# A change to a kernel

A Trainium2 kernel in raw Bass. Each change is traced through the code before it is run; then its result is given, and at the end why.

## The inputs

From the reference program:

~~~python
D_MODEL = 1024
BATCH = 1
SEQ = 256
DEPTH = 2
N_MEM = 256
D_MIX = D_MODEL
CONV_HEADS = 4
CONV_DIM = D_MIX // 4
CONV_WIDTH = 3
REC_HEADS = 4
REC_DIM = D_MIX // 2
REC_HEAD_DIM = REC_DIM // REC_HEADS
REC_EXPAND = 128
REC_FDIM = REC_HEADS * REC_EXPAND
CHUNK = 64
POOL_DIM = D_MIX - CONV_DIM - REC_DIM
POOL_WINDOWS = (2, 4, 8, 16)
POOL_GROUP = POOL_DIM // len(POOL_WINDOWS)
D_IN = 3 * CONV_DIM + 2 * REC_FDIM + 2 * REC_DIM + POOL_DIM
CA_HEADS = 4
CA_HEAD_DIM = D_MODEL // CA_HEADS
D_FF = 2816
ALPHA = (2.0 * DEPTH) ** 0.25
BETA = (8.0 * DEPTH) ** -0.25
LN_EPS = 1e-5
RMS_EPS = 1e-6
DEPTH_2 = 1
PLE_DIM = 256
LRU_WIDTH = D_MODEL
LRU_BLOCKS = 8
LRU_BLOCK = LRU_WIDTH // LRU_BLOCKS
CONV_WIDTH_2 = 4
LRU_C = 8.0
LRU_A_MIN = 0.9
LRU_A_MAX = 0.999
GLA_HEADS = 4
GLA_DK = D_MODEL // 2 // GLA_HEADS
GLA_DV = D_MODEL // GLA_HEADS
GLA_RANK = 16
GLA_TAU = 16.0
GLA_CHUNK = 64
N_EXPERTS = 32
TOP_K = 4
D_FF_2 = D_MODEL
SWIGLU_LIMIT = 7.0
SWIGLU_ALPHA = 1.702
def setup_inputs(seed=0):
    out = dict(first_inputs(seed))
    for name, value in second_inputs(seed + 1).items():
        if name != "x":
            out[name + "_2"] = value
    return out
def setup_inputs(seed=0):
    import zlib
    import numpy as np
    out = dict(_drawn_inputs(seed))
    spreads = {}
    factors = {'rec_norm_g': 4.74,
     'pool_scale': 3.691,
     'ln2_g_2': 8.66,
     'ln2_b_2': 8.146,
     'w_ple_gate_2': 23.656,
     'b_ple_gate_2': 200.0,
     'p_2': 5.97,
     'w_ple_2': 5.932}
    for name, (base, spread) in spreads.items():
        noise = np.random.default_rng([zlib.crc32(name.encode()), seed]).standard_normal(out[name].shape)
        drawn = base * np.exp(spread * noise) if base else spread * noise
        out[name] = __import__('jax').numpy.asarray(drawn.astype(out[name].dtype))
    for name, factor in factors.items():
        out[name] = (out[name] * factor).astype(out[name].dtype)
    return out
~~~

## The kernel

This version passes the check below. Parts that the changes do not touch are left out, as marked.

~~~python
from contextlib import ExitStack, contextmanager
import numpy as np
import concourse.bass as bass
from concourse import mybir
F32 = mybir.dt.float32
F32R = mybir.dt.float32r
U8 = mybir.dt.uint8
ALU = mybir.AluOpType
ACT = mybir.ActivationFunctionType
AX = mybir.AxisListType
P = 128
T = 256
TT = T // P
D = 1024
DT = D // P
# ... lines 16 to 19 left out
RING = 12
SLOT = 2048
# ... lines 22 to 26 left out
EXPERTS = 32
TOPK = 4
LIMIT = 7.0
CAP = 64
SIG_ALPHA = 1.702
# ... lines 32 to 41 left out
WORK = 20804
HDH, HDL, MEMH = Q, PR, MEMT
WH, XH, XL, ML = 6, 9, 10, 11
LNP = {0: KT, 1: PR, 2: KT, 3: IG, "A": IG, "B": IG}
# ... lines 46 to 58 stand in the diff
    def __init__(self):
        self.place, self.per = {}, {}
        self.old_place, self.old_per = None, None
        self.slots = {}
# ... lines 63 to 67 left out
    def __init__(self, book, sem, key, unit=1):
        self.book, self.sem, self.key, self.unit = book, sem, key, unit
        self.n, self.loops = 0, []
    def add(self, name):
        self.n += 1
        assert (self.key, name) not in self.book.place, (self.key, name)
        self.book.place[self.key, name] = (self.n, tuple(self.loops))
        return self.sem
    def at(self, name, plus=0, **iters):
        if self.book.old_place is None:
            return 1
        n, loops = self.book.old_place[self.key, name]
        v = plus + n
        for loop in loops:
            per = self.book.old_per[self.key, loop]
            it = iters[loop] if loop in iters else self.book.iters[loop]
            if per and not (isinstance(it, int) and it == 0):
                v = v + it * per
        return v * self.unit
@contextmanager
def counted(book, eng, name, n, lines, also=None):
# ... lines 89 to 101 left out
class Fork:
    def __init__(self, book, eng, name, lines):
        self.book, self.eng, self.name, self.lines = book, eng, name, lines
        self.start = [ln.n for ln in lines]
        self.most = list(self.start)
    def end(self, branch, offset):
        for i, ln in enumerate(self.lines):
            self.book.place[ln.key, (self.name, branch)] = (ln.n, ())
            if self.book.old_place is not None:
                ends = [self.book.old_place[ln.key, (self.name, b)][0] for b in ("few", "many")]
                if max(ends) > ln.n:
                    if ln.n > self.start[i]:
                        self.eng.wait_ge(ln.sem, ln.n + offset[i])
                    self.eng.sem_inc(ln.sem, max(ends) - ln.n)
# ... lines 116 to 120 left out
    def level(self, branch, ln):
        mark = (self.name, "level")
        self.book.place[ln.key, mark + (branch,)] = (ln.n, ())
        if self.book.old_place is not None:
            most = max(self.book.old_place[ln.key, mark + (b,)][0] for b in ("few", "many"))
            if most > ln.n:
                self.eng.wait_ge(ln.sem, ln.n)
                self.eng.sem_inc(ln.sem, most - ln.n)
# ... lines 129 to 151 left out
def program(nc, book, a):
    book.iters = {}
    with ExitStack() as ctx:
        def sb(name, shape, dt=F32):
            return ctx.enter_context(nc.sbuf_tensor(name, shape, dt))
        def line(name, unit=1):
            return Line(book, ctx.enter_context(nc.semaphore(name)), name, unit)
        with nc.sbuf_tensor("ring", [P, RING, SLOT], F32) as ring, nc.sbuf_tensor("work", [P, WORK], F32) as work:
# ... lines 160 to 163 left out
        work_halves, at = {}, 0
# ... lines 165 to 193 left out
        ps = ctx.enter_context(nc.psum_tensor("ps", [P, 8, 512], F32))
        loaded = [line(f"loaded{s}", 16) for s in range(SPARE + 2)]
        used = [line(f"used{s}") for s in range(SPARE + 2)]
        emptied = [line(f"emptied{b}") for b in range(8)]
        pe_full = line("pe_full")
        act_done = line("act_done")
        dve_done = line("dve_done")
# ... lines 201 to 203 left out
        sel_ready = line("sel_ready")
        h_ready = line("h_ready")
        x_in = [line(f"x_in{t}", 16) for t in range(TT)]
        opening_in = line("opening_in", 16)
        lnp_in = line("lnp_in", 16)
        prm = line("param_loads", 16)
# ... lines 210 to 215 stand in the diff
        order = split_order()
        place_of = {name: n for n, name in enumerate(order)}
        half_split = {"xa1"} | {name for L in range(LAYERS) for name in
                                (("rf1", L), ("cq1", L), (("f1", L), "up", 0), (("f2", L), "up", 0))}
        def w(off, size, shape=None, **kw):
            v = work[:, off:off + size]
            return v.rearrange(shape, **kw) if shape else v
# ... lines 223 to 287 left out
        def cell(s):
            if s >= SPARE:
                return spare[:, s - SPARE, :]
            return ring[:, s, :] if s < RING else w(EXTRA[s - RING], SLOT)
        def weight(i, what, k):
            return ("moe", i, what, k)
        def split_gate(t, j):
            return t == 1 or j > 0
        def gate_halves(tile, t):
# ... lines 297 to 306 stand in the diff
            s = slot_of[name]
            eng.wait_ge(used[s].sem, used[s].at(name, plus + 1, **iters))
        def plain(eng):
            eng.sem_inc(passed, 1)
        block = ctx.enter_context(nc.Block())
        @block.sync
        def _(sp):
# ... lines 314 to 316 left out
            pos, size = [0], [WH]
            def opening_tile(name, src):
# ... lines 319 to 322 left out
                sp.wait_ge(used[s].sem, used[s].at(name))
                for x in range(2):
                    sp.dma_start(ring[:, s, x * 1024:x * 1024 + 1024].rearrange("p (k n) -> p k n", n=CH),
                                 src[:, 4 * x:4 * x + 4, :]).then_inc(loaded[s].add(name) if x else opening_in.add("first"), 16)
                    if x == 0:
                        sp.dma_start(h[:, 1, :], xin[:, 1, :]).then_inc(x_in[1].add("x"), 16)
            def load(name, src, shape, part=P, **kw):
# ... lines 330 to 337 left out
                dst = ring[0:part, s, 0:n]
                if shape:
                    dst = dst.rearrange(shape, **kw)
                sp.wait_ge(used[s].sem, used[s].at(name))
                sp.dma_start(dst, src).then_inc(loaded[s].sem, 16)
            def load_pair(name, second, src):
# ... lines 344 to 347 left out
                for x, i in ((name, s), (second, s2)):
                    used[i].add(x)
                    slot_of[x] = i
                    sp.wait_ge(used[i].sem, used[i].at(x))
                    plain(sp)
                if s == SPARE:
                    sp.dma_start(spare[:], src.rearrange("p (s n) -> p s n", s=2)).then_inc(loaded[s].sem, 16)
# ... lines 355 to 357 left out
                if s < RING:
                    sp.dma_start(ring[:, s:s + 2, :].rearrange("p s n -> p (s n)"), src).then_inc(loaded[s].sem, 16)
# ... lines 360 to 364 left out
                else:
                    sp.wait_ge(h_ready.sem, h_ready.at(("h", ("A",))))
                    sp.wait_ge(dve_done.sem, dve_done.at("rows"))
                    sp.wait_ge(pe_full.sem, pe_full.at(("ple", 1, 1)))
                lo, step = EXTRA[s - RING], EXTRA[s2 - RING] - EXTRA[s - RING]
                off = max(0, lo + 2 * step - WORK)
                dst = w(lo - off, 2 * step, "p (s n) -> p s n", s=2)[:, :, off:off + SLOT]
                sp.dma_start(dst, src.rearrange("p (s n) -> p s n", s=2)).then_inc(loaded[s].sem, 16)
            def load_single(name, src):
                s = CELLS[pos[0] % len(CELLS)]
                pos[0] += 1
                loaded[s].add(name)
                used[s].add(name)
# ... lines 378 to 383 stand in the diff
                    used[i].add(x)
                    slot_of[x] = i
                    sp.wait_ge(used[i].sem, used[i].at(x))
                    plain(sp)
                sp.dma_start(spare[:], src.rearrange("p (s n) -> p s n", s=2)).then_inc(loaded[SPARE].sem, 16)
            def columns(wt, c0):
                return wt.rearrange("(k p) n -> p k n", p=P)[:, :, c0:c0 + CH]
            def rows(wt, k0, n=2):
# ... lines 392 to 398 left out
            def params():
                sp.dma_start(cnt[:], a["c_cnt"]).then_inc(prm.add("cnt"), 16)
                sp.dma_start(brout[:], a["b_router_2"]).then_inc(prm.add("brout"), 16)
                def row(name, b, at):
                    src = a[name]
# ... lines 404 to 425 left out
            def ffn(tag, wg, wu, wd):
# ... lines 427 to 434 left out
                def down(c):
                    load((tag, "down", c), d[:, L, 2 * c:2 * c + 2, :], "p (k n) -> p k n", k=2)
# ... lines 437 to 441 left out
                if tag[0] == "f2":
                    sp.wait_ge(pe_full.sem, pe_full.at(("sc", 3, L)))
# ... lines 444 to 460 left out
            for L in range(LAYERS):
# ... lines 462 to 484 left out
                sp.wait_ge(pe_full.sem, pe_full.at(("ms", "r", 1, L)))
# ... lines 486 to 528 left out
            for j in range(4):
                load(f"w2o{j}", rows(wout2, 2 * j), "p (k n) -> p k n", k=2)
            wup = a["w_up_2"].rearrange("a e (k p r) n -> p (a e) k (r n)", p=P, r=2)
            wdn = a["w_down_2"].rearrange("a e (j p r) n -> p (a e) j (r n)", p=P, r=4)
            sp.wait_ge(pe_full.sem, pe_full.at(("O", "g", 3)))
            sp.dma_start(w(PTOK, 512, "p (t n) -> p t n", t=TT),
# ... lines 535 to 576 stand in the diff
            slot_of["last norm"] = s
            sp.wait_ge(used[s].sem, used[s].at("last norm"))
            for i, x in enumerate(("ln2_g_2", "ln2_b_2")):
                sp.dma_start(ring[:, s, i * D:i * D + D], a[x][0:1, :].to_broadcast([P, D]))\
                    .then_inc(loaded[s].add("last norm" if i else "last norm scale"), 16)
            out = a["out"].rearrange("a (t p) n -> p (a t) n", p=P)
            for t, lo, n in PARTS:
                sp.wait_ge(dve_done.sem, dve_done.at(("out", t, lo, "few")))
# ... lines 585 to 587 left out
        def _(pe):
            def open_bank(b, name):
                emptied[b].add(name)
                pe.wait_ge(emptied[b].sem, emptied[b].at(name))
            def evacuated(b, name):
                pe.wait_ge(emptied[b].sem, emptied[b].at(name, 1))
            def arrived(name, plus=0):
                s = slot_of[name]
                pe.wait_ge(loaded[s].sem, loaded[s].at(name, plus))
                return s
            def release(mm, name):
                mm.then_inc(used[slot_of[name]].sem, 1)
            def full(mm, name):
                mm.then_inc(pe_full.add(name), 1)
# ... lines 602 to 650 left out
            def halves(k0, xhigh=xh, xlow=xl):
# ... lines 652 to 730 left out
            def ffn(tag, before, after):
# ... lines 732 to 739 left out
                def gate_up(c):
                    by_columns_wide((tag, "gate", c), (2, 3))
                    by_columns_wide((tag, "up", c), (0, 1))
# ... lines 743 to 936 left out
            def opening_columns(name):
                def part(t, k0):
# ... lines 939 to 1156 left out
            def whole_rows(name, lhs, is_first, is_last, here=False):
                s = slot_of[name] if here else arrived(name)
                for kk in range(2):
                    for t in range(TT):
                        for half in range(2):
                            mm = pe.matmul(ps[:, 4 + 2 * t + half, :], lhs(kk, t),
                                           cell(s)[:, kk * D + half * 512:kk * D + half * 512 + 512],
                                           start=(is_first and kk == 0), stop=(is_last and kk == 1))
                mm.then_inc(used[s].sem, 1)
            def gather_rows(name):
                open_bank(2, name)
                for t in range(TT):
                    for half in range(2):
# ... lines 1170 to 1178 stand in the diff
                                       skip_group_check=True)
                        if name == "end few":
                            full(mm, (name, t, half))
                if name != "end few":
                    full(mm, name)
            def few():
                def expert_rows_biases():
                    evacuated(3, "gT")
                    pe.wait_ge(bias_in.sem, bias_in.at("bdown"))
                    for t in range(TT):
                        for half in range(2):
                            pe.matmul(ps[:, 4 + 2 * t + half, :], group(work, t, half)[:, GT:GT + P],
                                      group(work, t, half)[:, BDOWN:BDOWN + 512], start=False, stop=False,
                                      skip_group_check=True)
                def gate_up(ph):
                    for x in range(2):
                        open_bank(x, (ph, "gu", x))
                    def gate_up_half(k, x):
                        s = slot_of[weight(ph, "u", k)]
                        for lo, c0 in ((0, 0), (CAP, D)):
                            mm = pe.matmul(ps[lo:lo + CAP, x, :], work[:, XG + k * CAP:XG + k * CAP + CAP],
# ... lines 1200 to 1228 stand in the diff
                    pe.wait_ge(emptied[x].sem, emptied[x].at((ph, "gu", x), 1))
                    emptied[x].add((ph, "gut", x))
                    for f in range(4):
                        mm = pe.transpose(ps[:, x, f * P:f * P + P],
                                          gut[:, bass.ds(512 * x + f, P, step=4)], ident[:])
# ... lines 1234 to 1290 stand in the diff
                def gate_up(ph, j):
                    for what, bank, c0 in (("g", 2 * (j % 2), 0), ("u", 2 * (j % 2) + 1, D)):
                        open_bank(bank, (ph, "all", what, j))
                        for pt in range(2):
# ... lines 1295 to 1301 stand in the diff
                                if (j, what, pt) == (3, "u", 1):
# ... lines 1303 to 1329 stand in the diff
                        open_bank(b, "summed")
                        mm = pe.matmul(ps[:, b, :], ident[:], hn[:, t, half * 512:half * 512 + 512],
                                       start=True, stop=True)
                        full(mm, ("end many", t, half))
                for b in range(3):
                    gate_bias("many", b)
            def gate_bias(branch, b):
                row = arrived("bpg")
                open_bank(b, ("pg", branch))
                t, lo, n = PARTS[b]
                mm = pe.matmul(ps[:, b, 0:n], ones[0:1, :], ring[0:1, row, lo:lo + n], start=True, stop=False)
                if b == 4:
                    mm.then_inc(used[row].sem, 1)
# ... lines 1343 to 1356 left out
            def gate_projection(branch):
                last = ("B", branch)
                def last_turn(t):
                    b = t_bank(last, t)
                    for x in range(2):
                        open_bank(b + x, ("T", last, t))
                        if branch == "many":
                            pe.wait_ge(dve_done.sem, dve_done.at(("hn" if x else "hn half", last, t)))
# ... lines 1365 to 1367 left out
                def first_turned():
                    pe.wait_ge(act_done.sem, act_done.at(("turned", last, 0)))
# ... lines 1370 to 1400 left out
            pe.wait_ge(dve_done.sem, dve_done.at("rows"))
            pe.wait_ge(sel_ready.sem, sel_ready.at("sel0"))
# ... lines 1403 to 1406 left out
            pe.wait_ge(dve_done.sem, dve_done.at("gates"))
# ... lines 1408 to 1421 left out
        def _(act):
            def done(ins, name):
                ins.then_inc(act_done.add(name), 1)
            def mine(name):
                act.wait_ge(act_done.sem, act_done.at(name))
            def copy_out(bank, dst, src=None):
                nc.scalar.copy(dst, ps[:, bank, :] if src is None else src).then_inc(emptied[bank].sem, 1)
            def pe_group(name):
                act.wait_ge(pe_full.sem, pe_full.at(name))
            def bank_empty(b, name):
                act.wait_ge(emptied[b].sem, emptied[b].at(name, 1))
            def high(name):
                s = slot_of[name]
                act.wait_ge(loaded[s].sem, loaded[s].at(name))
# ... lines 1436 to 1459 left out
            def root_table():
                nc.scalar.activation(small[:, 61:62], epsc[:, 0:1], ACT.Sqrt)
# ... lines 1462 to 1620 left out
            def cross_attention(L):
# ... lines 1622 to 1624 left out
                def expo(hd):
                    b = hd % 2
                    act.wait_ge(dve_done.sem, dve_done.at(("nm", hd, L)))
                    for t in range(TT):
                        ins = nc.scalar.activation(work[:, FQ + 512 * b + t * T:FQ + 512 * b + t * T + T],
                                                   ps[:, b, t * T:t * T + T], ACT.Exp, bias=smax[:, hd, t:t + 1],
                                                   scale=1.0 / 16, accum_out=ssum[:, hd, t:t + 1])
                        if t == 1:
                            ins.then_inc(emptied[b].sem, 1)
                def turned(hd, bank):
                    pe_group(("pT", hd, L))
                    copy_out(bank, w(FK + 512 * (hd % 2), 512))
# ... lines 1637 to 1683 left out
            nc.scalar.copy(work[0:16, FQ:FQ + T], ps[0:16, 0, 0:T]).then_inc(emptied[0].sem, 1)
# ... lines 1685 to 1754 left out
            for j in range(4):
# ... lines 1756 to 1760 left out
                nc.scalar.activation(work[:, TH + 512 * (j % 2):TH + 512 * (j % 2) + 512], ps[:, j % 2, :],
                                     ACT.Sigmoid).then_inc(emptied[j % 2].sem, 1)
# ... lines 1763 to 1777 left out
            def weight_high(j):
                s = slot_of[f"w2o{j}"]
                act.wait_ge(loaded[s].sem, loaded[s].at(f"w2o{j}"))
# ... lines 1781 to 1811 left out
            def last_embedded():
                embedded(1, 1)
                pe_group("gT")
                nc.scalar.copy(w(GT, P), ps[:, 3, 0:P]).then_inc(emptied[3].sem, 1)
# ... lines 1816 to 1824 stand in the diff
                    copy_out(1, gut[:, 512:1024])
# ... lines 1826 to 1852 stand in the diff
                        act.wait_ge(emptied[2 * (j % 2)].sem, emptied[2 * (j % 2)].at((ph, "all", "g", j), 1))
                        done(nc.scalar.activation(w(SG, 512), w(GH, 512), ACT.Sigmoid, scale=SIG_ALPHA), (ph, "sg", j))
                pe_group("xg0")
                act.sem_inc(emptied[2].sem, 1)
                last_embedded()
                expert(HEAD)
# ... lines 1859 to 1862 left out
            def gated(branch):
                last = ("B", branch)
# ... lines 1865 to 1874 left out
                def pg_high(j):
                    s = slot_of[f"pg{j}"]
                    gate_high_free(act, j)
                    act.wait_ge(loaded[s].sem, loaded[s].at(f"pg{j}"))
                    done(nc.scalar.copy(ring_halves[GATE_HIGH[j]][:], ring[:, s, :]), ("pg high", j, branch))
                def rows_std(t):
                    act.wait_ge(dve_done.sem, dve_done.at(("var", last, t)))
# ... lines 1882 to 1918 left out
        def _(dve):
            v = nc.vector
            links = [0]
            def done(ins, name):
                ins.then_inc(dve_done.add(name), 1)
# ... lines 1924 to 1930 left out
            def pe_group(name):
                dve.wait_ge(pe_full.sem, pe_full.at(name))
# ... lines 1933 to 2004 left out
            def ffn(tag):
                opening = tag == ("f1", 0)
                def high_side(what, c):
                    act_event(("low side", what, tag, c))
                    at, b = (FQ, 2) if what == "gate" else (FK, 0)
                    for pt in range(2):
                        x = w(at + 512 * (c % 2) + pt * T, T)
                        v.tensor_tensor(x, x, ps[:, b + pt, 0:T], ALU.add).then_inc(emptied[b + pt].sem, 1)
# ... lines 2013 to 2393 left out
            def select_rows(i, t):
                pos, chosen, _ = of_expert(i, t)
                return v.tensor_scalar(w(GS + t * CAP, CAP), w(IOTA, CAP), pos, chosen, ALU.is_equal, ALU.mult)
            def select(i, name):
                for t in range(TT):
                    ins = select_rows(i, t)
                ins.then_inc(sel_ready.add(name), 1)
# ... lines 2401 to 2413 left out
            select_rows(0, 1).then_inc(sel_ready.add("sel0"), 1)
# ... lines 2415 to 2426 left out
            done(v.tensor_copy(w(GATES4, P, "p (t h e) -> p t h e", t=TT, h=2),
                               w(GATES, 64, "p (t h e) -> p t h e", t=TT, h=1).broadcast_to([P, TT, 2, 32])), "gates")
            mine("gates")
            bank_empty(3, "bup")
            def biases_out():
                for b in range(4, 8):
                    t, half = (b - 4) // 2, b % 2
# ... lines 2434 to 2441 stand in the diff
                    if ph == LAST:
                        done(ins, "last gates")
                    else:
                        select(e + 1, (ph, "sel"))
                    for x in range(2):
# ... lines 2447 to 2449 left out
                        gh, uh = (w(o + 256 * x, 256) for o in (GH, UH))
                        tiles = lambda ap: ap.rearrange("p (f c) -> p f c", f=4)
                        gu = ps[:, x, :].rearrange("p (f c) -> p f c", f=4)
                        link(v.tensor_tensor(tiles(gh), gu[:, :, 0:CAP], bg, ALU.add))
                        done(v.tensor_scalar(gh, gh, LIMIT, None, ALU.min), (ph, "gh", x))
                        v.tensor_tensor(tiles(uh), gu[:, :, CAP:P], bu, ALU.add).then_inc(emptied[x].sem, 1)
                        bank_empty(x, (ph, "gut", x))
# ... lines 2457 to 2463 stand in the diff
                    for half in range(2):
                        b = 4 + 2 * t + half
# ... lines 2466 to 2476 stand in the diff
                mine("rows")
                biases_out()
                def swish(ph, e, j):
                    g = 2 * (j % 2)
                    gh, uh, sg = (w(o, 512) for o in (GH, UH, SG))
# ... lines 2482 to 2496 left out
                    bank_empty(g + 1, (ph, "all", "u", j))
                    link(v.tensor_scalar(uh, uh, -LIMIT, 1.0, ALU.max, ALU.add))
                    bank_empty(g, (ph, "all", "g", j))
# ... lines 2500 to 2508 stand in the diff
                            b = 4 + 2 * t + half
                            x = hn[:, t, half * 512:half * 512 + 512]
                            v.scalar_tensor_tensor(out=x, in0=ps[:, b, :], scalar=at_expert(e, GATES + 32 * t),
# ... lines 2512 to 2522 stand in the diff
                    pe_group(("end " + branch, t, half))
                    c = slice(half * 512, half * 512 + 512)
                    b = 4 + 2 * t + half
# ... lines 2526 to 2530 left out
                def rows_kept(t):
# ... lines 2532 to 2534 left out
                    for b in (4 + 2 * t, 5 + 2 * t):
                        dve.wait_ge(emptied[b].sem, emptied[b].at(("T", last, t)))
                def statistics(t):
                    for half in range(2):
                        b = 4 + 2 * t + half
                        if branch == "many":
                            dve.wait_ge(emptied[b].sem, emptied[b].at(("T", last, t)))
# ... lines 2542 to 2604 left out
                dve.wait_ge(loaded[s].sem, loaded[s].at("last norm"))
# ... lines 2606 to 2638 left out
        def _(pool):
            g = nc.gpsimd
            def done(ins, name):
                ins.then_inc(pool_done.add(name), 1)
# ... lines 2643 to 2658 left out
            for s in range(SPARE + 2):
                pool.sem_inc(used[s].sem, 1)
# ... lines 2661 to 2703 left out
LOGIT, CHOSEN, GATES, GT, POS, GS, GG, TOP = 0, 64, 128, 192, 448, 640, 768, 20512
IOTA = BEFORE + P
BUP, ACTS, XG, YS, GGT = 3072, 3584, 4096, 4608, 5120
GH, UH, SG = 6144, 6656, 7168
ACTT, SGB = 3584, 11776
# ... lines 2709 to 2743 left out
~~~

## The check

Each version is built for the chip and then run in the instruction-level simulator with its race detector on. The run must end, and the outputs must be finite and agree with the reference within bounds. A version can fail by a data race, a semaphore race, a deadlock, NaN or inf, wrong values, a read of memory that it has not written, or a refusal by the build. The simulator fills memory that was never written with NaN and refuses most reads of bytes that still belong to an earlier tile.

## Change 1, to the kernel above

~~~diff
--- before.py
+++ after.py
@@ -46,13 +46,13 @@
 BDOWN, BUPROWS, ROUTER, BEFORE = 5632, TH + 1024, 20000, 20256
 EXTRA = (XC, R, 1024, Y, V, IG)
 SPARE = RING + len(EXTRA)
-CELLS = (6, 7, 8, 9, 0, 1, 12, 13, 2, 3, SPARE, SPARE + 1, 4, 5, 10, 11, 14, 15, 16, 17)
+CELLS = (SPARE, SPARE + 1, 6, 7, 8, 9, 0, 1, 12, 13, 2, 3, 4, 5, 10, 11, 14, 15, 16, 17)
 TURN = len(CELLS) // 4
 TURNS = (EXPERTS - 2) // TURN
-HEAD, LAST = 0, TURN + 1
+HEAD, LAST, END = 0, TURN + 1, TURN + 2
 PTOK, PTURN, PLE = AA, AA + 512, TH
 FIRST_PAIR = WH
-GATE_FIRST, GATE_HIGH = 11, {1: 5, 3: 6, 2: 8, 0: 7}
+GATE_FIRST, GATE_HIGH = 11, {1: 5, 3: 8, 2: 6, 0: 7}
 GATE_ORDER = (1, 3, 2, 0)
 PARTS = ((0, 0, 512), (0, 512, 512), (1, 0, 512), (1, 512, 256), (1, 768, 256))
 class Book:
@@ -210,6 +210,7 @@
         tables = line("tables", 16)
         ple_in = line("ple_in", 16)
         bias_in = line("bias_in", 16)
+        first_half_in = line("first_half_in", 16)
         out_done = line("out_done", 16)
         passed = ctx.enter_context(nc.semaphore("passed"))
         slot_of = book.slots
@@ -297,10 +298,10 @@
             tok = slice(t * P, t * P + P)
             return tile[:, 0 if t else 2:DT, tok]
         def gate_high_free(eng, j):
-            for what, n in (("u", DT), ("d", 4)):
+            for i, what, n in ((LAST, "u", DT), (LAST, "d", 4), (END, "d", 4)):
                 for k in range(n):
-                    if slot_of.get(weight(LAST, what, k)) == GATE_HIGH[j]:
-                        slot_used(eng, weight(LAST, what, k))
+                    if slot_of.get(weight(i, what, k)) == GATE_HIGH[j]:
+                        slot_used(eng, weight(i, what, k))
         gut = hT[:].rearrange("p k t -> p (k t)")
         rows_of = gut[:, 1024:1536]
         def slot_used(eng, name, plus=0, **iters):
@@ -378,6 +379,17 @@
                 slot_of[name] = s
                 sp.wait_ge(used[s].sem, used[s].at(name))
                 sp.dma_start(cell(s), src).then_inc(loaded[s].sem, 16)
+            def load_halves(name, src):
+                s = CELLS[pos[0] % len(CELLS)]
+                pos[0] += 1
+                loaded[s].add(name)
+                used[s].add(name)
+                slot_of[name] = s
+                sp.wait_ge(used[s].sem, used[s].at(name))
+                for x in range(2):
+                    dst, part = (v.rearrange("p (k n) -> p k n", k=2)[:, :, 512 * x:512 * x + 512]
+                                 for v in (cell(s), src))
+                    sp.dma_start(dst, part).then_inc(loaded[s].sem if x else first_half_in.add(name), 16)
             def load_spare(name, second, src):
                 loaded[SPARE].add(name)
                 for x, i in ((name, SPARE), (second, SPARE + 1)):
@@ -535,42 +547,41 @@
                          a["p_2"].rearrange("l a (t p) n -> p (l a t) n", p=P)).then_inc(ple_in.add("ptok"), 16)
             sp.dma_start(w(V, 2048, "p (k n) -> p k n", k=2), rows(a["w_ple_2"].rearrange("a k n -> (a k) n"), 0))\
                 .then_inc(ple_in.add("wple"), 16)
-            load_spare(weight(HEAD, "d", 2), weight(HEAD, "d", 3), wdn[:, 0, 1, :])
+            load_spare(weight(HEAD, "u", 0), weight(HEAD, "u", 1), wup[:, 0, 0, :])
             def bias_loads():
                 src = a["b_down_2"].rearrange("a e n -> (a e) n")
                 for g in range(4):
                     sp.dma_start(work[32 * g:32 * g + 32, BDOWN:BDOWN + 512],
                                  src[:, 512 * (g % 2):512 * (g % 2) + 512])\
                         .then_inc(bias_in.add(("bdown", g) if g < 3 else "bdown"), 16)
-            def expert_up(i, e):
-                for k in range(0, DT, 2):
+            def expert_up(i, e, k0=0):
+                for k in range(k0, DT, 2):
                     load_pair(weight(i, "u", k), weight(i, "u", k + 1), wup[:, e, k // 2, :])
-            def expert_down(i, e, js=(0, 2)):
-                for j in js:
+            def down_tile(e, j):
+                return wdn[:, e, j // 2, SLOT * (j % 2):SLOT * (j % 2) + SLOT]
+            def step(i, e):
+                expert_up(i, e + 1)
+                for j in (0, 2):
                     load_pair(weight(i, "d", j), weight(i, "d", j + 1), wdn[:, e, j // 2, :])
-            def expert(i, e):
-                expert_up(i, e)
-                expert_down(i, e)
-            pos[0] = 0
+            pos[0] = 2
             slot_used(sp, "ma3")
-            expert_up(HEAD, 0)
-            expert_down(HEAD, 0, (0,))
-            pos[0] += 2
+            expert_up(HEAD, 0, 2)
+            sp.wait_ge(dve_done.sem, dve_done.at(("y", "g", 3)))
             bias_loads()
             with counted(book, sp, "e", TURNS, loaded + used) as e:
                 for i in range(1, LAST):
-                    expert(i, e * TURN + i)
-            for k in (0, 2, 4):
-                load_pair(weight(LAST, "u", k), weight(LAST, "u", k + 1), wup[:, EXPERTS - 1, k // 2, :])
-            for k in (6, 7):
-                load_single(weight(LAST, "u", k), wup[:, EXPERTS - 1, 3, SLOT * (k - 6):SLOT * (k - 5)])
-            expert_down(LAST, EXPERTS - 1, (0,))
+                    step(i, e * TURN + (i - 1))
+            expert_up(LAST, EXPERTS - 1)
+            load_pair(weight(LAST, "d", 0), weight(LAST, "d", 1), wdn[:, EXPERTS - 2, 0, :])
             for j in (2, 3):
-                load_single(weight(LAST, "d", j), wdn[:, EXPERTS - 1, 1, SLOT * (j - 2):SLOT * (j - 1)])
+                load_single(weight(LAST, "d", j), down_tile(EXPERTS - 2, j))
+            for j in range(3):
+                load_single(weight(END, "d", j), down_tile(EXPERTS - 1, j))
+            load_halves(weight(END, "d", 3), down_tile(EXPERTS - 1, 3))
             pos[0], size[0] = GATE_FIRST, RING
             load("bpg", a["b_ple_gate_2"], None, part=1)
             wpg = a["w_ple_gate_2"].rearrange("a k n -> (a k) n")
-            for j in GATE_ORDER:
+            for j in (0,) + GATE_ORDER[:3]:
                 load(f"pg{j}", rows(wpg, 2 * j), "p (k n) -> p k n", k=2)
             s = pos[0] % RING
             used[s].add("last norm")
@@ -1170,9 +1181,9 @@
                         mm = pe.matmul(ps[half * CAP:half * CAP + CAP, 2, :], work[:, GS + t * CAP:GS + t * CAP + CAP],
                                        h[:, t, half * 512:half * 512 + 512], start=(t == 0), stop=(t == TT - 1))
                 full(mm, name)
-            def combine(name):
-                for t in range(TT):
-                    for half in range(2):
+            def combine(name, halves=(0, 1)):
+                for half in halves:
+                    for t in range(TT):
                         lo = half * CAP
                         mm = pe.matmul(ps[:, 4 + 2 * t + half, :], work[lo:lo + CAP, GGT + t * P:GGT + t * P + P],
                                        work[lo:lo + CAP, YS:YS + 512], start=False, stop=False,
@@ -1200,29 +1211,25 @@
                                            cell(s)[:, c0 + 512 * x:c0 + 512 * x + 512],
                                            start=(k == 0), stop=(k == DT - 1))
                         return mm
-                    for k in range(DT - 2 if ph != LAST else DT - 1):
+                    for k in range(DT - 2):
                         if k % 2 == 0:
                             arrived(weight(ph, "u", k))
                         for x in range(2):
                             mm = gate_up_half(k, x)
                         release(mm, weight(ph, "u", k))
-                    arrived(weight(ph, "u", DT - 2 if ph != LAST else DT - 1))
+                    arrived(weight(ph, "u", DT - 2))
                     for x in range(2):
-                        for k in (DT - 2, DT - 1) if ph != LAST else (DT - 1,):
+                        for k in (DT - 2, DT - 1):
                             mm = gate_up_half(k, x)
                             if x:
                                 release(mm, weight(ph, "u", k))
                             elif k == DT - 1:
                                 full(mm, (ph, "gu", 0))
-                def combine_last():
-                    pe.wait_ge(emptied[3].sem, emptied[3].at((TURN, "y"), 1, few=TURNS - 1))
-                    pe.wait_ge(emptied[2].sem, emptied[2].at((TURN, "GT"), 1, few=TURNS - 1))
-                    combine((LAST, "back"))
                 def rows_turned(name, turned_name):
                     evacuated(2, name)
-                    open_bank(0, turned_name)
+                    open_bank(2, turned_name)
                     for b in range(4):
-                        mm = pe.transpose(ps[:, 0, b * P:b * P + P],
+                        mm = pe.transpose(ps[:, 2, b * P:b * P + P],
                                           rows_of[:, bass.ds(CH * (b // 2) + b % 2, P, step=2)], ident[:])
                     full(mm, turned_name)
                 def turned(ph, x):
@@ -1234,57 +1241,93 @@
                     full(mm, (ph, "gut", x))
                 def gates_turned(ph):
                     open_bank(2, (ph, "GT"))
-                    if ph == LAST:
+                    if ph == END:
                         pe.wait_ge(dve_done.sem, dve_done.at("last gates"))
                     for t in range(TT):
                         mm = pe.transpose(ps[:, 2, t * P:t * P + P], work[:, GG + t * P:GG + t * P + P], ident[:])
                     full(mm, (ph, "GT"))
+                def down_product(acts, s, j, kk, half, bank):
+                    f = 2 * j + kk
+                    return pe.matmul(ps[half * CAP:half * CAP + CAP, bank, :],
+                                     work[:, acts + f * CAP:acts + f * CAP + CAP],
+                                     cell(s)[:, kk * D + half * 512:kk * D + half * 512 + 512],
+                                     start=(f == 0), stop=(f == DT - 1))
                 def down(ph):
                     open_bank(3, (ph, "y"))
+                    if ph == LAST:
+                        pe.wait_ge(dve_done.sem, dve_done.at("last gates"))
                     for j in range(4):
-                        if j % 2 == 0:
-                            pe.wait_ge(dve_done.sem, dve_done.at((ph, "acts", j // 2)))
                         name = weight(ph, "d", j)
                         s = arrived(name) if j % 2 == 0 or (ph, j) == (LAST, 3) else slot_of[name]
                         for kk in range(2):
-                            f = 2 * j + kk
                             for half in range(2):
-                                mm = pe.matmul(ps[half * CAP:half * CAP + CAP, 3, :],
-                                               work[:, ACTS + f * CAP:ACTS + f * CAP + CAP],
-                                               cell(s)[:, kk * D + half * 512:kk * D + half * 512 + 512],
-                                               start=(f == 0), stop=(f == DT - 1))
+                                mm = down_product(ACTS, s, j, kk, half, 3)
                         mm.then_inc(used[s].sem, 1)
-                def expert(ph):
+                def last_down():
+                    open_bank(3, (END, "y", 0))
+                    open_bank(1, (END, "y", 1))
+                    for j in range(4):
+                        if j % 2 == 0:
+                            pe.wait_ge(dve_done.sem, dve_done.at((LAST, "acts", j // 2)))
+                        name = weight(END, "d", j)
+                        if j < 3:
+                            s = arrived(name)
+                            for kk in range(2):
+                                for half in range(2):
+                                    mm = down_product(XG, s, j, kk, half, 3 - 2 * half)
+                        else:
+                            s = slot_of[name]
+                            pe.wait_ge(first_half_in.sem, first_half_in.at(name))
+                            for half in range(2):
+                                if half:
+                                    arrived(name)
+                                for kk in range(2):
+                                    mm = down_product(XG, s, j, kk, half, 3 - 2 * half)
+                                if half == 0:
+                                    full(mm, (END, "y", 0))
+                        mm.then_inc(used[s].sem, 1)
+                def step(ph):
+                    if ph != HEAD:
+                        gates_turned(ph)
                     gate_up(ph)
+                    pe.wait_ge(sel_ready.sem, sel_ready.at((ph, "sel")))
+                    gather_rows((ph, "xg"))
+                    if ph != HEAD:
+                        down(ph)
+                    rows_turned((ph, "xg"), (ph, "xgt"))
                     turned(ph, 0)
-                    if ph != LAST:
-                        pe.wait_ge(sel_ready.sem, sel_ready.at((ph, "sel")))
-                        gather_rows((ph, "xg"))
                     turned(ph, 1)
-                    if ph == HEAD:
-                        for b in range(4, 8):
-                            emptied[b].add("rows in")
-                    elif ph != LAST:
+                    if ph != HEAD:
+                        evacuated(3, (ph, "y"))
                         combine((ph, "back"))
-                    else:
-                        combine_last()
-                    if ph != LAST:
-                        rows_turned((ph, "xg"), (ph, "xgt"))
-                    gates_turned(ph)
-                    down(ph)
+                def last_step():
+                    gates_turned(LAST)
+                    gate_up(LAST)
+                    expert_rows_biases()
+                    turned(LAST, 0)
+                    turned(LAST, 1)
+                    down(LAST)
+                    evacuated(3, (LAST, "y"))
+                    evacuated(2, (LAST, "GT"))
+                    combine((LAST, "back"))
+                    gates_turned(END)
+                for b in range(4, 8):
+                    emptied[b].add("rows in")
                 rows_turned("xg0", "xgt0")
-                expert(HEAD)
+                step(HEAD)
                 pe.wait_ge(dve_done.sem, dve_done.at("rows in"))
-                expert_rows_biases()
                 with counted(book, pe, "few", TURNS, emptied + [pe_full], "e"):
                     for i in range(1, LAST):
-                        expert(i)
-                expert(LAST)
-                gate_bias("few", 0)
-                evacuated(3, (LAST, "y"))
-                combine("end few")
-                gate_bias("few", 1)
-                gate_bias("few", 2)
+                        step(i)
+                last_step()
+                last_down()
+                evacuated(2, (END, "GT"))
+                evacuated(3, (END, "y", 0))
+                combine("end few", (0,))
+                evacuated(1, (END, "y", 1))
+                combine("end few", (1,))
+                for b in range(3):
+                    gate_bias("few", b)
                 for k in range(2):
                     pe.matmul(ps[:, 3, 0:P], ident[:], ident[:], start=True, stop=True)
             def many():
@@ -1295,7 +1338,7 @@
                             o = c0 + 512 * (j // 2) + 2 * (j % 2) + pt
                             for k in range(DT):
                                 s = slot_of[weight(ph, "u", k)]
-                                if (j, what, pt) == (0, "g", 0) and (k % 2 == 0 or (ph, k) == (LAST, 7)):
+                                if (j, what, pt) == (0, "g", 0) and k % 2 == 0:
                                     arrived(weight(ph, "u", k))
                                 mm = pe.matmul(ps[:, bank, pt * T:pt * T + T], cell(s)[:, bass.ds(o, P, step=4)],
                                                hT[:, k, :], start=(k == 0), stop=(k == DT - 1))
@@ -1303,27 +1346,27 @@
                                     mm.then_inc(used[s].sem, 1)
                         if (j, what) != (3, "u"):
                             full(mm, (ph, "all", what, j))
-                def down(ph, j):
-                    pe.wait_ge(dve_done.sem, dve_done.at((ph, "act", j)))
-                    whole_rows(weight(ph, "d", j),
-                               lambda kk, t: work[:, ACTT + (2 * j + kk) * T + t * P:ACTT + (2 * j + kk) * T + t * P + P],
-                               j == 0, j == 3, here=j % 2 == 1 and (ph, j) != (LAST, 3))
-                def expert(ph):
-                    gate_up(ph, 0)
-                    gate_up(ph, 1)
+                def down(ph):
                     open_acc((ph, "moe"))
-                    down(ph, 0)
-                    gate_up(ph, 2)
-                    down(ph, 1)
-                    gate_up(ph, 3)
-                    down(ph, 2)
-                    down(ph, 3)
+                    for j in range(4):
+                        if (ph, j) == (END, 3):
+                            pe.wait_ge(first_half_in.sem, first_half_in.at(weight(END, "d", 3)))
+                        whole_rows(weight(ph, "d", j),
+                                   lambda kk, t: work[:, ACTT + (2 * j + kk) * T + t * P:ACTT + (2 * j + kk) * T + t * P + P],
+                                   j == 0, j == 3, here=j % 2 == 1 and ph != END and (ph, j) != (LAST, 3))
+                def step(ph):
+                    if ph != HEAD:
+                        down(ph)
+                    for j in range(4):
+                        gate_up(ph, j)
+                    pe.wait_ge(dve_done.sem, dve_done.at((ph, "act", 3)))
                 expert_biases()
-                expert(HEAD)
+                step(HEAD)
                 with counted(book, pe, "many", TURNS, emptied + [pe_full], "e"):
                     for i in range(1, LAST):
-                        expert(i)
-                expert(LAST)
+                        step(i)
+                step(LAST)
+                down(END)
                 for t in range(TT):
                     for half in range(2):
                         b = 4 + 2 * t + half
@@ -1816,9 +1859,19 @@
             def few():
                 def columns_back(name):
                     pe_group(name)
-                    copy_out(0, w(XG, 512, "p (x b c) -> p b x c", x=2, b=4),
-                             ps[:, 0, :].rearrange("p (b x c) -> p b x c", b=4, x=2))
-                def expert(ph):
+                    copy_out(2, w(XG, 512, "p (x b c) -> p b x c", x=2, b=4),
+                             ps[:, 2, :].rearrange("p (b x c) -> p b x c", b=4, x=2))
+                def gates_back(ph):
+                    pe_group((ph, "GT"))
+                    nc.scalar.copy(w(GGT, 256), ps[:, 2, 0:256]).then_inc(emptied[2].sem, 1)
+                def sigmoids(ph):
+                    for x in range(2):
+                        act.wait_ge(dve_done.sem, dve_done.at((ph, "gh", x)))
+                        done(nc.scalar.activation(w(SG + 256 * x, 256), w(GH + 256 * x, 256), ACT.Sigmoid,
+                                                  scale=SIG_ALPHA), (ph, "sig", x))
+                def step(ph):
+                    if ph != HEAD:
+                        gates_back(ph)
                     pe_group((ph, "gu", 0))
                     copy_out(0, gut[:, 0:512])
                     slot_used(act, weight(ph, "u", DT - 1))
@@ -1826,27 +1879,29 @@
                     if ph != LAST:
                         pe_group((ph, "xg"))
                         copy_out(2, rows_of)
-                    for x in range(2):
-                        act.wait_ge(dve_done.sem, dve_done.at((ph, "gh", x)))
-                        done(nc.scalar.activation(w(SG + 256 * x, 256), w(GH + 256 * x, 256), ACT.Sigmoid,
-                                                  scale=SIG_ALPHA), (ph, "sig", x))
+                    else:
+                        sigmoids(ph)
+                    if ph != HEAD:
+                        slot_used(act, weight(ph, "d", 3))
+                        copy_out(3, w(YS, 512))
                     if ph != LAST:
                         columns_back((ph, "xgt"))
-                    pe_group((ph, "GT"))
-                    nc.scalar.copy(w(GGT, 256), ps[:, 2, 0:256]).then_inc(emptied[2].sem, 1)
-                    if ph == LAST:
-                        root_table()
-                    slot_used(act, weight(ph, "d", 3))
-                    copy_out(3, w(YS, 512))
+                        sigmoids(ph)
                 pe_group("xg0")
                 copy_out(2, rows_of)
                 columns_back("xgt0")
                 last_embedded()
-                expert(HEAD)
+                step(HEAD)
                 with counted(book, act, "few", TURNS, [act_done], "e"):
                     for i in range(1, LAST):
-                        expert(i)
-                expert(LAST)
+                        step(i)
+                step(LAST)
+                gates_back(END)
+                root_table()
+                pe_group((END, "y", 0))
+                copy_out(3, work[0:CAP, YS:YS + 512], ps[0:CAP, 3, :])
+                slot_used(act, weight(END, "d", 3))
+                copy_out(1, work[CAP:P, YS:YS + 512], ps[CAP:P, 1, :])
             def many():
                 def expert(ph):
                     for j in range(4):
@@ -2434,8 +2489,8 @@
                     v.tensor_copy(hn[:, t, half * 512:half * 512 + 512], ps[:, b, :]).then_inc(emptied[b].sem, 1)
                 link(v.memset(small[:, 63:64], 0.0))
             def few():
-                def expert(ph, e):
-                    dve.wait_ge(pe_full.sem, pe_full.at((ph, "gut", 0), -1))
+                def step(ph, e):
+                    pe_group((ph, "GT") if ph != HEAD else "xg0")
                     for t in range(TT):
                         pos, _, gate = of_expert(e, t)
                         ins = v.tensor_scalar(w(GG + t * P, P), w(IOTA, P), pos, gate, ALU.is_equal, ALU.mult)
@@ -2457,7 +2512,7 @@
                         link(v.tensor_scalar(uh, uh, LIMIT, -LIMIT, ALU.min, ALU.max))
                         link(v.scalar_tensor_tensor(out=uh, in0=uh, scalar=1.0, in1=gh, op0=ALU.add, op1=ALU.mult))
                         dve.wait_ge(act_done.sem, act_done.at((ph, "sig", x)))
-                        done(v.tensor_tensor(w(ACTS + 256 * x, 256), uh, w(SG + 256 * x, 256), ALU.mult),
+                        done(v.tensor_tensor(w((XG if ph == LAST else ACTS) + 256 * x, 256), uh, w(SG + 256 * x, 256), ALU.mult),
                              (ph, "acts", x))
                 mine("rows")
                 for t in range(TT):
@@ -2466,11 +2521,11 @@
                         bank_empty(b, ("ple", 1 - t, half))
                         ins = v.tensor_scalar(ps[:, b, :], h[:, t, half * 512:half * 512 + 512], ALPHA2, None, ALU.mult)
                 done(ins, "rows in")
-                expert(HEAD, 0)
+                step(HEAD, 0)
                 with counted(book, dve, "few", TURNS, [dve_done, sel_ready], "e") as e:
                     for i in range(1, LAST):
-                        expert(i, e * TURN + i)
-                expert(LAST, EXPERTS - 1)
+                        step(i, e * TURN + i)
+                step(LAST, EXPERTS - 1)
             def many():
                 pe_group("bd")
                 dve.wait_ge(h_ready.sem, h_ready.at(("h", ("A",))))
@@ -2500,9 +2555,7 @@
                     link(v.tensor_tensor(uh, uh, gh, ALU.mult))
                     dve.wait_ge(act_done.sem, act_done.at((ph, "sg", j)))
                     done(v.tensor_tensor(work[:, ACTT + 512 * j:ACTT + 512 * j + 512], uh, sg, ALU.mult), (ph, "act", j))
-                def expert(ph, e):
-                    for j in range(4):
-                        swish(ph, e, j)
+                def gathered(ph, e):
                     slot_used(dve, weight(ph, "d", 3))
                     for t in range(TT):
                         for half in range(2):
@@ -2512,11 +2565,17 @@
                                                    in1=x, op0=ALU.mult, op1=ALU.add).then_inc(emptied[b].sem, 1)
                     for b in range(4, 8):
                         bank_empty(b, (ph, "moe"))
-                expert(HEAD, 0)
+                def step(ph, e):
+                    if ph != HEAD:
+                        gathered(ph, e - 1)
+                    for j in range(4):
+                        swish(ph, e, j)
+                step(HEAD, 0)
                 with counted(book, dve, "many", TURNS, [dve_done], "e") as e:
                     for i in range(1, LAST):
-                        expert(i, e * TURN + i)
-                expert(LAST, EXPERTS - 1)
+                        step(i, e * TURN + i)
+                step(LAST, EXPERTS - 1)
+                gathered(END, EXPERTS - 1)
             def finish(branch):
                 last = ("B", branch)
                 def joined(t, half):
~~~

### Trace

1. The diff in order.
 - Constants: `CELLS` is rotated so that SPARE, SPARE+1 lead; new phase `END`; `GATE_HIGH` swaps slots 6 and 8.
 - New semaphore line `first_half_in`.
 - `gate_high_free` also checks END's "d" tiles.
 - New `load_halves`: one slot, two DMAs, two semaphores.
 - SP stream: HEAD has up tiles only; step i loads up of e+1 and down of e; LAST and END tails; gate tiles in the order 0, 1, 3, 2.
 - PE few: `combine` takes halves; `rows_turned` moves from bank 0 to bank 2; `down` lags one step; `last_down` uses banks 3 and 1; `expert_rows_biases` moves to `last_step`.
 - PE many: `down` lags one step.
 - ACT few: `columns_back` reads bank 2; sigmoids are reordered; END copies are added.
 - DVE: the wait before GG changes; LAST's acts go to XG; many gathers lag.

2. Slots. `CELLS` has 20 entries, so TURN = 5, TURNS = 30 // 5 = 6, LAST = 6, END = 7. HEAD takes positions 0 to 7: SPARE, SPARE+1, 6, 7, 8, 9, 0, 1. A turn takes 5 × 12 = 60 positions, a multiple of 20, so each turn starts at position 8. First trip, i=1, e=0: up of expert 1, down of expert 0. Last trip, e=5, i=5: up 30, down 29. LAST: up 31 in 12, 13, 2, 3, 4, 5, 10, 11; down 30 in 14, 15, 16, 17. END: down 31 in SPARE, SPARE+1, 6, 7. All 32 experts get both halves.

3. Gate slots: bpg 11, pg0 in 0, pg1 in 1, pg3 in 2, pg2 in 3, last norm in 4. Are the high halves (5, 8, 6, 7) free? Slot 5 is LAST u5, slot 6 is END d2 and slot 7 is END d3; all three are found by `gate_high_free`. Slot 8 was last phase 5's d0, which has no entry. In few, ACT has passed `slot_used(act, weight(ph, "d", 3))` for phase 5, and that matmul follows d0's in PE order (matmuls complete in program order, the Trainium skill's TensorE page states). That closes slot 8 for few.

4. `load_halves`: columns 512x to 512x+511 of both k rows. `last_down` half 0 reads `kk * D + 0..511` after `first_half_in`, and half 1 reads after `arrived(name)`. In many, END's j=3 waits on both. The halves match.

5. Lagging `down(ph)` lost its wait on acts. Who orders ACTS of the previous expert? DVE writes those in step ph-1, then GG and the selection of step ph; PE waits `sel_ready.at((ph, "sel"))` before `gather_rows`, ahead of `down`. For LAST it waits "last gates". The reverse hazard: DVE's new acts follow the "gut" transposes, which PE issues after `down` in an ordinary step. In LAST the transposes come first, and there the acts go to XG, whose readers in `gate_up(LAST)` precede the transposes. Closed both ways.

6. GGT and YS. `gates_back(ph)` writes GGT after (ph, "GT"), which follows `combine` of ph-1. PE's opening of bank 2 for (ph, "xg") needs GT evacuated, so `combine` sees GGT. YS is written after d3 is used and `combine` waits `evacuated(3, (ph, "y"))`. Closed.

7. Bank balance in a middle step. Bank 0: opens gu and gut, increments from `copy_out(0, ...)` and DVE's `uh` add. Bank 2: opens GT, xg, xgt, increments from `gates_back`, `rows_of`, `columns_back`. HEAD has no GT on either side. The counts agree, so no deadlock appears here.

8. XG. `columns_back` on ACT writes XG (4096 to 4607) and `gate_up(ph)` on PE reads `work[:, XG + k * CAP:XG + k * CAP + CAP]`. What makes PE wait for that copy? The old `rows_turned` wrote bank 0, and the next `gate_up` began with `open_bank(0, (ph, "gu", 0))`, so it waited until ACT had emptied bank 0, meaning XG was written. Now the copy increments `emptied[2]`. For phases 1 to 6, `gates_turned(ph)` starts with `open_bank(2, (ph, "GT"))`, which waits for the evacuation of the previous xgt. That covers those phases.

9. Does HEAD have it too? PE runs `rows_turned("xg0", "xgt0")`, then `step(HEAD)`. `if ph != HEAD: gates_turned(ph)` is skipped, so `gate_up(HEAD)` comes next. Its waits are `open_bank(0, ...)`, `open_bank(1, ...)` and `arrived(weight(HEAD, "u", k))`. None names bank 2. Bank 2's next opening is in `gather_rows((HEAD, "xg"))`, after `gate_up`, too late for the reads of XG.

10. Could banks 0 or 1 still imply it? They would have to be emptied after `columns_back("xgt0")`, by ACT or by an engine that has waited for that copy. After that call ACT runs `last_embedded()`: `embedded(1, 1)` and the copy of bank 3. DVE's `bank_empty(b, ("ple", 1 - t, half))` with `b = 4 + 2 * t + half` puts ("ple", 1, 1) in bank 5. So neither empties bank 0 or 1. The printed earlier emptyings of those banks, such as the sigmoids with `emptied[j % 2]`, precede `columns_back`.

11. Could the weights imply it? HEAD's loads wait on "ma3", `used` and earlier events; slots SPARE, 6 to 9, 0 and 1 have no wait on `columns_back`. The `sel_ready` wait follows `gate_up`. So after the last xgt0 transpose PE may start its first gate matmul at once, while ACT must first wait for that same transpose, via `pe_group(name)`, and then copy 512 columns from PSUM. The Trainium skill's overview says engines run in parallel and synchronise only through semaphores; none stands between this write and this read.

12. Remaining places. `last_down` opens banks 3 and 1 with matching copies of partitions 0 to 63 and 64 to 127, and `combine` by halves waits on each. Moving `expert_rows_biases` keeps its gT and bdown waits. The many branch's lagging `down` is preceded by `(ph, "act", 3)` at the end of each step. Nothing further shows.

13. Forecast. The unordered pair is ACT's write of XG for expert 0 against PE's reads of XG in `gate_up(HEAD)`. It is met at the very start of the few branch, on every schedule, as no semaphore chain joins the two. XG's bytes may hold older finite data, so wrong values could follow, but the race detector reports first.

Verdict before the run: it fails with a data race (chance of passing: 6 in 100).

### Result

The version failed with a data race.

~~~text
RaceCondition: Single-core race (core 0)
WRITE(work) without proper synchronization with prior op READ(work) which is PE instruction #8293, but this WRITE is only synchronized with PE instructions through #8289.
Prior Instruction I-10239 :  PE Matmult out=[dt.float32@ps_set+262656:[[4096, 64], [1, 512]]] in=[dt.float32@spare_set+1536:[[4096, 128], [1, 512]], dt.float32@work_set+4096:[[20804, 128], [1, 64]]] start_tensor_calc=True stop_tensor_calc=False tile_size=(128, 64) tile_position=(0, 64)  update:S[used18]++1
Current Instruction I-14308 : ACT TensorCopy wait:S[pe_full]>=162 out=[dt.float32@work_set+4096:[[20804, 128], [64, 4], [256, 2], [1, 64]]] in=[dt.float32@ps_set+1024:[[4096, 128], [1, 512]]]  update:S[emptied2]++1
~~~

## Trying a fix

Steps 8 to 11 found it. PE #8293 is `gate_up(HEAD)`'s fourth matmul (k=0, x=1, c0=D), reading XG at 4096 of `work` and the weights from SPARE, slot 18; the ACT write, `columns_back("xgt0")`, covers PE only through #8289. Before HEAD, PE must await bank 2's evacuation.

~~~diff
--- before.py
+++ after.py
@@ -1315,4 +1315,5 @@
                     emptied[b].add("rows in")
                 rows_turned("xg0", "xgt0")
+                evacuated(2, "xgt0")
                 step(HEAD)
                 pe.wait_ge(dve_done.sem, dve_done.at("rows in"))
~~~

`evacuated(2, "xgt0")` waits for the increment on the XG copy, so every HEAD gate matmul follows it. It adds no count, and ACT needs only the already issued transposes, so no deadlock arises. Later phases already wait at `gates_turned`. The remaining risk is a fault hidden later, such as the earlier GG write after "xg0" or the bias loads, whose neighbours are partly left out. Chance of passing: 80 in 100.

The patched version passed the check.

The passing run bears out the cause: with `evacuated(2, "xgt0")` the race is gone and the check meets no second fault. The patched version was not run on a chip. The line cures the fault with one wait on the copy's own increment. It gives up only the overlap of that copy with PE's first HEAD matmuls, which was the race. The wait could also stand in `gate_up` for HEAD, before its first read of XG.

## Why change 1 failed

Engines are ordered only through semaphores, as the Trainium skill's overview states. Before the change, the first wait of `gate_up(HEAD)`, `open_bank(0, (ph, "gu", 0))`, protected these reads, because the rows were turned into bank 0 and ACT's copy emptied that same bank. By that rule a chip could be harmed too, as PE can multiply stale XG.

The trace in hindsight. The forecast was right. Steps 8, 9 and 11 hold and decide it. Step 10 leaned on the left-out body of `embedded`, and step 11 on left-out lines of the loads. The message settles both: it names the read as the prior operation, so PE reached it before the copy and no chain held it back, and the copy's own wait on PE does not reach that read. For steps 4 and 12, on the `first_half_in` halves and `last_down`, the only support from a run is the patched version's pass in the simulator. The message lies in the few branch, and no printed run shows the many branch, so what steps 4 and 12 say of it rests on the code alone. Step 1's word "rotated" does not fit: only the pair SPARE, SPARE+1 moves to the front of `CELLS`, and the other entries keep their order.

To carry over. When a change moves a result to another PSUM bank, list which later bank-open wait also guarded the SBUF bytes copied out of the old bank. Check that every pass, above all one where a conditional skips the new opening, still waits before those bytes are read.
